# A change to a kernel

A Trainium2 kernel in raw Bass. Each change is traced through the code before it is run; then its result is given, and at the end why.

## The inputs

From the reference program:

~~~python
D_MODEL = 2048
BATCH = 1
SEQ = 256
DEPTH = 1
MIX_WIDTH = D_MODEL
RWKV_WIDTH = MIX_WIDTH // 2
RWKV_HEAD = 64
RWKV_HEADS = RWKV_WIDTH // RWKV_HEAD
DECAY_LORA = 64
AAA_LORA = 64
GATE_LORA = 160
RWKV_LN_EPS = 64e-5
ATT_WIDTH = MIX_WIDTH - RWKV_WIDTH
ATT_HEAD = 128
ATT_HEADS = ATT_WIDTH // ATT_HEAD
ATT_KV_HEADS = 2
IDX_HEADS = 16
IDX_HEAD = 64
TOPK_MAX = 256
Q_BLOCK = 128
ROPE_THETA = 500000.0
N_MEM = 256
CROSS_HEADS = 4
CROSS_HEAD = 128
D_FF = 4 * D_MODEL
NORM_EPS = 1e-5
RWKV_SPLITS = (RWKV_WIDTH, RWKV_WIDTH, RWKV_WIDTH, DECAY_LORA, AAA_LORA, GATE_LORA)
ATT_SPLITS = (ATT_WIDTH, ATT_KV_HEADS * ATT_HEAD, ATT_KV_HEADS * ATT_HEAD,
              IDX_HEADS * IDX_HEAD, IDX_HEAD, IDX_HEADS)
RWKV_COLS = sum(RWKV_SPLITS)
ATT_COLS = sum(ATT_SPLITS)
IN_COLS = RWKV_COLS + ATT_COLS
GRID_W = 64
CTX_LEN = 256
N_MIXERS = 3
N_MOD = 6
EPS = 1e-6
NEG_INF = -1e30
D_FF_2 = 5632
FFN_CONV = 3
CHUNK = 128
A_WIDTH = 2 * D_MODEL
A_GROUPS = 16
NA_HEADS = 16
def setup_inputs(seed=0):
    out = dict(first_inputs(seed))
    for name, value in second_inputs(seed + 1).items():
        if name != "x":
            out[name + "_2"] = value
    return out
def setup_inputs(seed=0):
    import zlib
    import numpy as np
    out = dict(_drawn_inputs(seed))
    spreads = {}
    factors = {'a0': 3.11,
     'k_k': 3.615,
     'lnx_w': 5.928,
     'lnx_b': 6.297,
     'norm_cross': 8.0,
     'norm_mem': 8.0,
     'norm_mlp': 7.546,
     'ffn_conv_b_2': 5.219}
    for name, (base, spread) in spreads.items():
        noise = np.random.default_rng([zlib.crc32(name.encode()), seed]).standard_normal(out[name].shape)
        drawn = base * np.exp(spread * noise) if base else spread * noise
        out[name] = jnp.asarray(drawn.astype(out[name].dtype))
    for name, factor in factors.items():
        out[name] = (out[name] * factor).astype(out[name].dtype)
    return out
~~~

## The kernel

This version passes the check below. Parts that the changes do not touch are left out, as marked.

~~~python
from contextlib import ExitStack
import numpy as np
import concourse.bass as bass
from concourse import mybir
F32 = mybir.dt.float32
F32R = mybir.dt.float32r
I32 = mybir.dt.int32
U8 = mybir.dt.uint8
ALU = mybir.AluOpType
ACT = mybir.ActivationFunctionType
AX_X = mybir.AxisListType.X
P = 128
T = 256
D = 2048
DC = D // P
# ... lines 16 to 20 left out
AWC = 4096 // P
RING = 4
SLOT = 1024
EPS_1 = 1e-5
EPS_2 = 1e-6
EPS_HEAD = 64e-5
THETA = 500000.0
ATT_SCALE = 128 ** -0.5
# ... lines 29 to 34 stand in the diff
                  ("norm_g0", DC), ("norm_g1", DC), ("final_g", DC), ("c", DC), ("ada_b", 96), ("g_v", AWC),
                  ("conv", FF2C * 8), ("mu", 27), ("w0", RWT), ("a0", RWT), ("k_k", RWT), ("k_a", RWT),
                  ("r_k", RWT), ("lnx_w", RWT), ("lnx_b", RWT), ("inv_freq", 2), ("i64", CH),
                  ("omu", 27)]:
    COL[_name] = _n
    _n += _w
NPAR = _n
NT = 48
# ... lines 43 to 46 left out
TW = T + 1
C_ID, C_ONES, C_BLK1, C_BLK64, C_ROPE, C_ROPEI, C_DUP, C_DUPR = range(8)
class Steps:
    def __init__(self, sems, names):
        self.sems, self.names, self.next = sems, names.split(), [0] * len(sems)
    def wait(self, eng, g, i, name):
        eng.wait_ge(self.sems[g], len(self.names) * i + self.names.index(name) + 1)
# ... lines 54 to 57 left out
def make_mixers(nc, at, sem, A, K, e):
    proj, par, col, one, ps, ident, act_in = (e[x] for x in "proj par col one ps ident act_in".split())
    apart = e["apart"]
# ... lines 61 to 79 left out
    def temps(name, shape, early, early_stride, late, late_stride):
        first, rest = lane(name + "_", shape, early, early_stride), lane(name, shape, late, late_stride)
# ... lines 82 to 173 left out
    def gpsimd(pool):
        k = [0]
        def link(ins):
            ins.then_inc(tab_p, 1)
            k[0] += 1
            pool.wait_ge(tab_p, k[0])
# ... lines 180 to 213 left out
    def bank(i, g, what):
        return ps[:, BANKS[i > 0][what](g), :]
# ... lines 216 to 377 left out
        def d(name, ins, chain=False):
# ... lines 379 to 456 left out
        def jd(name, ins, chain=False):
# ... lines 458 to 572 left out
    def pd(dve, i, g, name, ins, chain=False):
# ... lines 574 to 612 left out
            pd(dve, i, g, "at", dve.scalar_tensor_tensor(chunks(ar[q][:, 0, :]), chunks(kk[i][g][:, :]), -1.0, e1[q][:, :, 0:CH],
                                                    ALU.mult, ALU.mult))
# ... lines 615 to 625 left out
        def cd(i, g, name, ins, chain=False):
# ... lines 627 to 699 left out
                cd(i, g, "lo", dve.tensor_tensor(act_in[:, n, T:2 * T], yq[g][:, :], act_in[:, n, 0:T].bitcast(F32),
                                                 ALU.subtract))
# ... lines 702 to 723 left out
        def hd_(name, ins, chain=False):
# ... lines 725 to 804 left out
    def tensor(pe):
# ... lines 806 to 864 left out
        def applied(i):
# ... lines 866 to 885 left out
            for g in lanes:
                for c in range(3):
                    o, b = rows(c % 2), c // 2
                    bank = 4 * g + (0 if c == 1 else 3)
# ... lines 890 to 998 left out
def schedule(loop, iters, lens, split, evac, primed=False, ahead=None, aside=None, tail_first=False):
    S, R = sum(lens), RING + 1
    due, end = {}, 0
    for g, ln in enumerate(lens):
        end += ln
        for t in range(4):
            due.setdefault(max(R, end + 1 + (t * ln) // 8), []).append((g, t))
    assert max(due) < S + R
    for p in range(RING if primed else 0, R):
        split(0, p)
    def body(i, last):
        for p in range(R, S + R):
            if p < S:
                split(i, p)
            elif not last:
                split(i + 1, p - S)
            elif ahead and p - S < RING and not tail_first:
                ahead(0, p - S)
            for g, t in due.get(p, ()):
                evac(i, g, t)
            if aside:
                aside(i, p)
        if last and ahead and tail_first:
            for p in range(RING):
                ahead(0, p)
    loop(iters, body)
def looped(eng):
    def loop(iters, body):
# ... lines 1027 to 1031 left out
def unrolled(iters, body):
# ... lines 1033 to 1036 left out
def staged(t, *stages):
    for s, f in enumerate(stages):
        if t >= s and f:
            f(t - s)
    if t == 3:
        for q in range(1, len(stages)):
            for s in range(q, len(stages)):
                if stages[s]:
                    stages[s](3 - (s - q))
class Lin:
    def __init__(self, n0, g0, lens, iters):
        self.n0, self.g0, self.lens, self.iters, self.S = n0, g0, lens, iters, sum(lens)
        self.ends = [sum(lens[:k + 1]) for k in range(len(lens))]
        assert n0 % RING == 0 and self.S % RING == 0 and (iters == 1 or len(lens) % 2 == 0)
    def slot(self, i, p):
        return self.n0 + i * self.S + p
    def group(self, i, g):
        return self.g0 + i * len(self.lens) + g
    def tile(self, i, g, t):
        return 4 * self.group(i, g) + t
    def bank(self, g, t):
        return 4 * ((self.g0 + g) % 2) + t
def build(nc, A, out):
# ... lines 1060 to 1062 left out
    def sems(names):
        return [sem(x) for x in names.split()]
# ... lines 1065 to 1067 left out
    K = 1024
    def at(name, shape, off, dt=F32, end=None):
        size = 4
        for d in shape[1:]:
            size *= d
        assert off + size <= (room if end is None else end), (name, off, size)
        return nc.alloc_sbuf_tensor_at(name, shape, dt, offset=base + off)
    O_RAW, O_HI, O_LO, O_XN, O_ACT, O_P = 16 * K, 32 * K, 48 * K, 64 * K, 96 * K, 128 * K
    O_KV = O_P + (NT * TW * 4 + 31) // 32 * 32
    O_ADA = O_KV + 8 * K
    O_PAR = O_ADA + 8 * K
    O_TMP = O_PAR + (NPAR * 4 + 31) // 32 * 32
    h = at("h", [P, DC, T], 0)
    raw = at("raw", [P, RING, SLOT], O_RAW)
    whi = at("whi", [P, RING, SLOT], O_HI, F32R)
    wlo = at("wlo", [P, RING, SLOT], O_LO, F32R)
    xn = at("xn", [P, DC, 2 * T], O_XN, F32R)
    act_in = at("act_in", [P, DC, 2 * T], O_ACT, F32R)
# ... lines 1086 to 1090 left out
    tt = at("tt", [P, 4, T], O_TMP + 4 * K)
    ss = at("ss", [P, T], O_TMP + 8 * K)
    rstd = at("rstd", [P, T], O_TMP + 9 * K)
    half_x, root, rstd2 = hl[:, 0, :], hl[:, 1, :], hl[:, 2, :]
    ident = at("ident", [P, P], O_TMP + 10 * K)
# ... lines 1096 to 1107 left out
    sx = at("sx", [P, 2, 2, T], O_P + 40 * K)
    pxt = at("pxt", [P, 2, 4, P], O_P + 44 * K)
    stx = at("stx", [P, 4, 4], O_PAR + 4 * (COL["spare"]))
    tg = at("tg", [P, 4, T], O_P + 32 * K)
    sg = at("sg", [P, T], O_P + 36 * K)
# ... lines 1113 to 1123 stand in the diff
    ps = ctx.enter_context(nc.psum_tensor("ps", [P, 8, 512], F32))
    def col(name, j=0, n=1):
        c = COL[name] + j
        return par[:, bass.ds(c, n)] if not isinstance(c, int) else par[:, c:c + n]
    def one(x):
        return x.rearrange("p a c -> p (a c)")
    L, n, g = {}, 0, 0
    for name, it, lens in [("w_in", 6, [8, 8]), ("mix_out", 1, [8] * 4), ("kv", 1, [8, 8]), ("q", 1, [8]),
                           ("o", 1, [2] * 4), ("mlp", 4, [8] * 8), ("a_v", 4, [8, 8]), ("a_uo", 2, [8] * 8),
                           ("ffn", 2, [8] * 12), ("ffn_tail", 1, [8] * 6 + [6] * 4)]:
        L[name] = Lin(n, g, lens, it)
        n += it * sum(lens)
        g += it * len(lens)
    NSLOT = n
# ... lines 1138 to 1144 stand in the diff
    hi_done, lo_done, slot_used, tile_done, hl_done, evac_done = sems(
        "hi_done lo_done slot_used tile_done hl_done evac_done")
    ada_sum, ada_red, row_done, mod_done = sems("ada_sum ada_red row_done mod_done")
    par_in, const_in, mem_in, mix_in, out_in = sems("par_in const_in mem_in mix_in out_in")
    sq_done, ss_done, stat_done, rt_done, rs_done, rstd_done = sems(
        "sq_done ss_done stat_done rt_done rs_done rstd_done")
    rs2_done, xp_done, xh_done, xn_ready = sems("rs2_done xp_done xh_done xn_ready")
    h_sum, r_done, ah_done, ai_ready, g_done, v_done = sems("h_sum r_done ah_done ai_ready g_done v_done")
    cols_zero, silu_done, h_normed, fin_done = sems("cols_zero silu_done h_normed fin_done")
    x_t, x_a, x_d = sems("x_t x_a x_d")
# ... lines 1155 to 1163 stand in the diff
    XP = {nm: 16 * k for k, nm in enumerate(["mix", "mem", "cross", "mlp", "g0", "g1"])}
    HS = {"mix_out": (0, "cross"), "o": (16, "mlp"), "mlp": (32, "final"), "a_uo": (96, "g1"),
          "ffn": (128, "out"), "ffn_tail": (160, "out")}
    SQ_AT = {"mix_out": SQ["cross"][0], "o": SQ["mlp"][0], "mlp": SQ["final"][0], "a_uo": SQ["g1"][0],
             "ffn": SQ["out"][0], "ffn_tail": SQ["out"][0]}
    def sums_h(nm, i):
        return nm != "ffn" and isinstance(i, int) and i == L[nm].iters - 1
    AI = {"mlp": 0, "a_uo": 64, "ffn": 96, "ffn_tail": 128}
    def apart(eng):
        eng.nop(nofuse=True)
    mixer = make_mixers(nc, at, sem, A, K, dict(O_HI=O_HI, O_ACT=O_ACT, O_KV=O_KV, proj=proj, par=par,
                                                col=col, one=one, ps=ps, ident=ident, act_in=act_in,
                                                evac_done=evac_done, apart=apart, memx=memx, mem_in=mem_in, par_in=par_in,
# ... lines 1177 to 1188 stand in the diff
    def tile_wait(eng, lin, i, g, t):
        if t < 3:
            eng.wait_ge(tile_done, 3 * lin.group(i, g) + t + 1)
        else:
            eng.wait_ge(slot_used, lin.slot(i, lin.ends[g]) + RING)
# ... lines 1194 to 1241 left out
    def cross_tensor(pe):
# ... lines 1243 to 1257 left out
        for k in range(4):
# ... lines 1259 to 1267 left out
            if k >= 2:
                XD.wait(pe, 0, 0, f"lo{k - 2}")
            for m in range(2):
                ins = pe.matmul(ps[:, 4 * (k % 2) + 2, 0:T], vx[:, k, m, :],
                                pxt[:, k % 2, 2 * m:2 * m + 2, :].rearrange("p a b -> p (a b)"),
                                start=m == 0, stop=m == 1)
# ... lines 1274 to 1338 stand in the diff
        for q in range(4):
            sp.dma_start(h[:, 4 * q:4 * q + 4, :], A["xT"][:, 4 * q:4 * q + 4, :]).then_inc(x_in[q], 16)
        def load(n, r):
            sp.wait_ge(lo_done, n + 1)
            sp.dma_start(raw[:, r, :], A["stream"][bass.ds(n, 1), :, :].rearrange("a p c -> (a p) c"))\
              .then_inc(w_landed[r], 16)
        def load_ada(m, r):
            sp.wait_ge(ada_sum, 2 * m + 1)
            sp.dma_start(ada_land[r], A["ada"][bass.ds(m, 1), :, :].rearrange("a p c -> (a p) c"))\
              .then_inc(ada_landed[r], 16)
        def stream(n0, n1):
            with sp.Fori(0, (n1 - n0) // 4) as q:
                for r in range(4):
                    load(n0 + 4 * q + r, r)
        first = L["mix_out"].n0
        stream(0, first)
        mixer["sync"](sp)
# ... lines 1356 to 1377 stand in the diff
            sp.dma_start(out[:, 4 * q:4 * q + 4, :], fin[:, 4 * q:4 * q + 4, :]).then_inc(out_in, 16)
        sp.wait_ge(out_in, 64)
    @block.gpsimd
    def _(pool):
        pool.memset(proj[:, :, 0:1], 0.0).then_inc(cols_zero, 1)
# ... lines 1383 to 1386 left out
        def sum_squares(nm, part=None):
            n0 = SQ[nm][0]
            if NORM[nm] > 0 and nm != "mem":
                pool.wait_ge(stat_done, 1 if nm == "cross" else NORM[nm])
            if nm == "mem":
                pool.wait_ge(stat_done, 1)
                pool.sem_inc(ss_done, 1)
            for m in range(*SQ[nm]) if part is None else part:
                q, two = m - n0, nm == "final"
                pool.wait_ge(sq_done, m + 1)
                if m:
                    pool.wait_ge(ss_done, m)
                acc, new, first = (ssm, sqm[:, q % 4, :], q == 0) if nm == "mem" else (ss, tt[:, q % 4, :], q == 0)
                if two:
                    acc, new, first = (sg, tg[:, q // 2 % 4, :], q == 1) if q % 2 else (ss, tt[:, q // 2 % 4, :], q == 0)
                if first:
                    pool.tensor_copy(acc[:, :], new).then_inc(ss_done, 1)
                else:
                    pool.tensor_tensor(acc[:, :], acc[:, :], new, ALU.add).then_inc(ss_done, 1)
# ... lines 1406 to 1412 stand in the diff
        act.dma_start(par[:, :], A["par"]).then_inc(par_in, 16)
        act.dma_start(ident[:, :], A["const"][:, C_ID, :]).then_inc(const_in, 16)
        act.dma_start(ones[:, :], A["const"][:, C_ONES, :]).then_inc(const_in, 16)
        mixer["loads"](act)
        loop = looped(act)
        def split(lin):
            def f(i, p):
                r = p % RING
                act.wait_ge(w_landed[r], 16 * (lin.n0 // 4 + i * (lin.S // 4) + p // 4 + 1))
                act.wait_ge(slot_used, lin.slot(i, p) + 1)
                act.activation(whi[:, r, :], raw[:, r, :], ACT.Copy).then_inc(hi_done, 1)
            return f
        def half(lin, i, g, t):
            tile_wait(act, lin, i, g, t)
            act.wait_ge(evac_done, lin.tile(i, g, t) + 5)
            act.activation(hl[:, t, :], ps[:, lin.bank(g, t), T:2 * T], ACT.Copy).then_inc(hl_done, 1)
        def squares(src, dst, n0, chunks=range(DC)):
            for j in chunks:
                if j >= 4:
                    act.wait_ge(ss_done, n0 + j - 3)
                act.activation(dst[:, j % 4, :], src[:, j, :], ACT.Square).then_inc(sq_done, 1)
        def norm(nm):
            y, x = (nx[:, 1, :], nx[:, 0, :]) if nm in ("mem", "cross") else (root, half_x)
            act.wait_ge(rt_done, NORM[nm] + 1)
            act.activation(y, x, ACT.Sqrt, scale=-2.0).then_inc(rs_done, 1)
        def prepare(nm, shift=None, chunks=range(DC)):
            dst, x = act_in if nm == "cross" else xn, sqm if nm == "mem" else tt
            for j in chunks:
                act.wait_ge(xp_done, XP[nm] + j + 1)
                b = zero[:, :] if shift is None else mod[:, shift + j:shift + j + 1]
                act.activation(dst[:, j, 0:T], x[:, j % 4, :], ACT.Identity, bias=b).then_inc(xh_done, 1)
        def residual(nm, i, down):
            def f(g):
                def q(t):
# ... lines 1447 to 1450 left out
                    act.activation(tt[:, t, :], h[:, j, :], ACT.Square).then_inc(sq_done, 1)
                    if nm == "mlp":
                        if j >= 4:
                            act.wait_ge(ss_done, SQ_AT[nm] + 2 * (j - 4) + 2)
                        act.activation(tg[:, t, :], h[:, j, :], ACT.Square, scale=col("norm_final", j)).then_inc(sq_done, 1)
                return q
            return f
        def high(nm, i, m):
            act.wait_ge(r_done, AI[nm] + 16 * i + m + 1)
# ... lines 1460 to 1466 stand in the diff
            squares(h, tt, 0, range(4 * q, 4 * q + 4))
        for p in range(RING):
            split(L["w_in"])(0, p)
        act.wait_ge(par_in, 16)
        act.wait_ge(cols_zero, 2)
        act.activation(silu_c[:, :], col("c", 0, DC), ACT.Silu).then_inc(silu_done, 1)
        norm("mix")
        prepare("mix")
        def w_in(lin, i, g, t):
            def before(t):
                j = 8 * i + 4 * g + t
                if j in MIXED:
# ... lines 1479 to 1481 left out
                    act.wait_ge(evac_done, lin.tile(i, g, t) + 9)
# ... lines 1483 to 1485 left out
        def index(i, p):
            n = 16 * i + p
            if n == 6:
                mixer["rope_loads"](act)
            if n == 20:
                mixer["lora_act"](act)
            if n == 60:
                mixer["late_loads"](act)
            mixer["index_scalar"](act, n)
# ... lines 1495 to 1518 left out
        def mlp(lin, i, g, t):
# ... lines 1520 to 1523 left out
        run("mlp", mlp)
        def rows(nm, sums, n):
            act.wait_ge(ada_red, 1 if nm == "g0" else 3)
            act.activation(sums[0:n, 0, :], ps[0:n, red_bank[nm], :], ACT.Copy).then_inc(row_done, 1)
        norm("final")
# ... lines 1529 to 1554 stand in the diff
                staged(t, lambda t: half(lin, i, g, t), residual("a_uo", i, 4)(g))
        run("a_uo", a_uo)
        norm("g1")
        rows("g1", adb, 8)
        prepare("g1", 48)
        def ffn(nm, up):
            def f(lin, i, g, t):
# ... lines 1562 to 1564 left out
                def middle(t):
                    act.wait_ge(evac_done, lin.tile(i, g, t) + 9)
# ... lines 1567 to 1576 left out
                def hi(t):
# ... lines 1578 to 1585 left out
    def _(dve):
        dve.sem_inc(lo_done, RING)
        dve.sem_inc(evac_done, 8)
        dve.sem_inc(ada_sum, 7)
        loop = looped(dve)
        def split(lin):
            def f(i, p):
                r = p % RING
                n = lin.slot(i, p)
                dve.wait_ge(hi_done, n + 1)
# ... lines 1596 to 1608 stand in the diff
                    s = silu_c[:, 2 * (m % 8) + c:2 * (m % 8) + c + 1]
                    if m % 8 == 0 and c == 0:
                        ins = dve.tensor_scalar(dst, w, s, None, ALU.mult)
                    else:
                        dve.wait_ge(ada_sum, 2 * n + c + 7)
                        ins = dve.scalar_tensor_tensor(dst, w, s, dst, ALU.mult, ALU.add)
                    ins.then_inc(ada_sum, 1)
            return f
        def add(lin, i, g, t, dst):
            dve.wait_ge(hl_done, lin.tile(i, g, t) + 1)
            dve.tensor_tensor(dst, ps[:, lin.bank(g, t), 0:T], hl[:, t, :], ALU.add).then_inc(evac_done, 1)
        def norm(nm, eps, width=D):
            dve.wait_ge(stat_done, NORM[nm] + (2 if nm == "final" else 1))
            b = stat_bank[nm]
            if nm in norm_after:
                dve.wait_ge(evac_done, 8 + 4 * norm_after[nm])
            m = [4 * NORM[nm] + (nm not in ("mix", "mem", "cross", "mlp", "final"))]
            y = rstd[:, :] if nm != "g0" else rstd2
            half_x, root = (nx[:, 0, :], nx[:, 1, :]) if nm in ("mem", "cross") else (hl[:, 0, :], hl[:, 1, :])
            def link(ins):
                ins.then_inc(rstd_done, 1)
                m[0] += 1
                dve.wait_ge(rstd_done, m[0])
            if nm == "g0":
                m[0] -= 1
                link(dve.tensor_tensor(root, rstd[:, :], rstd[:, :], ALU.mult))
                dve.tensor_tensor(half_x, ps[:, b, T:2 * T], root, ALU.mult).then_inc(rs2_done, 1)
                dve.wait_ge(rs2_done, 1)
                dve.tensor_scalar(half_x, half_x, -0.5 / width, -0.5 * eps, ALU.mult, ALU.add).then_inc(rt_done, 1)
            else:
                dve.tensor_scalar(half_x, ps[:, b, 0:T], -0.5 / width, -0.5 * eps, ALU.mult, ALU.add).then_inc(rt_done, 1)
            dve.wait_ge(rs_done, NORM[nm] + 1)
            link(dve.reciprocal(y, root))
            link(dve.tensor_tensor(root, y, y, ALU.mult))
            link(dve.tensor_tensor(root, root, half_x, ALU.mult))
            link(dve.scalar_tensor_tensor(y, root, 1.5, y, ALU.add, ALU.mult))
        def prepare(nm, src, gain, shift=None, chunks=range(DC)):
# ... lines 1646 to 1666 left out
        def residual(nm, i, down, gate=None):
            def f(g):
                def q(t):
                    m = 4 * (g - down) + t
                    if not sums_h(nm, i):
                        dve.wait_ge(ss_done, SQ_AT[nm])
                    elif nm == "mlp":
                        dve.wait_ge(ss_done, SQ_AT[nm] + max(0, 2 * (m - 4) + 2))
                    else:
                        dve.wait_ge(ss_done, SQ_AT[nm] + max(0, m - 3))
                    add(L[nm], i, g, t, tt[:, t, :])
                    dve.wait_ge(evac_done, L[nm].tile(i, g, t) + 9)
# ... lines 1679 to 1684 left out
                return q
            return f
        def low(nm, i, m):
            dve.wait_ge(ah_done, AI[nm] + 16 * i + m + 1)
            dve.tensor_tensor(act_in[:, m, T:2 * T], tt[:, m % 4, :], act_in[:, m, 0:T].bitcast(F32), ALU.subtract)\
# ... lines 1690 to 1696 stand in the diff
        dve.wait_ge(par_in, 16)
        for p in range(RING):
            split(L["w_in"])(0, p)
        norm("mix", EPS_1)
        prepare("mix", h, lambda j: col("norm_mix", j))
        dve.wait_ge(silu_done, 1)
        dve.wait_ge(cols_zero, 2)
        dve.tensor_scalar(col("omu", 0, 27), col("mu", 0, 27), -1.0, 1.0, ALU.mult, ALU.add).then_inc(omu_done, 1)
        dve.wait_ge(omu_done, 1)
        def w_in(lin, i, g, t):
            def mix(t):
                j = 8 * i + 4 * g + t
                if j in MIXED:
                    dve.wait_ge(mb_done, MIXED.index(j) + 1)
                    x = proj[:, j, 1:TW]
                    dve.scalar_tensor_tensor(x, x, col("omu", mu_of(j)), tt[:, MIXED.index(j) % 4, :], ALU.mult, ALU.add)\
                       .then_inc(sh_done, 1)
# ... lines 1714 to 1737 left out
        def mlp(lin, i, g, t):
            def up(t):
                m = 4 * g + t
                dve.wait_ge(ss_done, SQ_AT["mlp"])
                add(lin, i, g, t, tt[:, t, :])
                dve.wait_ge(evac_done, lin.tile(i, g, t) + 9)
# ... lines 1744 to 1752 left out
        def modulation(q0, n, gain, nm):
            dve.tensor_tensor(mod[:, q0:q0 + n].rearrange("p (a t) -> p a t", t=4),
                              ps[:, red_bank[nm], 0:n].rearrange("p (t a) -> p a t", t=4),
                              col("ada_b", q0, n).rearrange("p (a t) -> p a t", t=4), ALU.add).then_inc(mod_done, 1)
            k = 1 if nm == "g0" else 3
            dve.wait_ge(mod_done, k)
            dst = 96 if nm == "g0" else 96 + DC
            dve.scalar_tensor_tensor(mod[:, dst:dst + DC], mod[:, gain:gain + DC], 1.0, col("norm_" + nm, 0, DC),
                                     ALU.add, ALU.mult).then_inc(mod_done, 1)
            dve.wait_ge(mod_done, k + 1)
# ... lines 1763 to 1776 stand in the diff
                add(lin, i, g, t, tt[:, t, :])
# ... lines 1778 to 1790 stand in the diff
        prepare("g1", h, lambda j: mod[:, 96 + DC + j:97 + DC + j], 48)
        dve.memset(zc[:, :, 0:1], 0.0).then_inc(pads, 1)
        dve.memset(zc[:, :, T + 1:T + 2], 0.0).then_inc(pads, 1)
        dve.wait_ge(pads, 2)
        def ffn(nm, up):
            def f(lin, i, g, t):
# ... lines 1797 to 1818 left out
                def lo(t):
# ... lines 1820 to 1830 left out
    def _(pe):
        pe.sem_inc(slot_used, RING)
        def group(lin, i, g, x, ready, aside=None):
            p0 = lin.ends[g] - lin.lens[g]
            for s in range(lin.lens[g]):
                r = (p0 + s) % RING
                if aside:
                    aside(g, s)
                pe.wait_ge(lo_done, lin.slot(i, p0 + s) + 1 + RING)
                for c in range(2):
                    kc = 2 * s + c
                    first, last = kc == 0, kc == 2 * lin.lens[g] - 1
                    if ready:
                        pe.wait_ge(ready[0], ready[1] + kc + 1)
                    for t in range(4):
                        if first:
                            pe.wait_ge(evac_done, lin.tile(i, g, t) + 1)
                        b = lin.bank(g, t)
                        w = slice(c * 512 + t * P, c * 512 + (t + 1) * P)
                        if not last:
                            pe.matmul(ps[:, b, :], whi[:, r, w], x[:, kc, :], start=first, stop=False)
                        ins = pe.matmul(ps[:, b, 0:T], wlo[:, r, w], x[:, kc, 0:T], start=False, stop=False)
                        if last:
                            ins = pe.matmul(ps[:, b, :], whi[:, r, w], x[:, kc, :], start=False, stop=True)
# ... lines 1855 to 1871 stand in the diff
            if after is not None:
                pe.wait_ge(evac_done, 4 * after + 1)
            pe.matmul(ps[:, b, 0:T], ones[:, :], (ssm if nm == "mem" else ss)[:, :], start=True, stop=True).then_inc(stat_done, 1)
        pe.wait_ge(const_in, 32)
        pe.wait_ge(cols_zero, 5)
        for j in range(DC):
            pe.wait_ge(sq_done, j + 1)
            pe.matmul(ps[:, stat_bank["mix"], 0:T], ones[:, :], tt[:, j % 4, :], start=j == 0, stop=j == DC - 1)\
              .then_inc(stat_done if j == DC - 1 else ss_done, 1)
        lin = L["w_in"]
# ... lines 1882 to 1886 left out
        pe.wait_ge(mixer["lo"], mixer["lo_all"])
        def mem_norm(g, s):
            if (g, s) == (1, 6):
                stat("mem", L["mix_out"].group(0, 2))
            if (g, s) == (2, 0):
                pe.wait_ge(rt_done, NORM["mem"] + 1)
# ... lines 1893 to 1907 left out
        def reduce_modulation(nm, after, sums, n, part):
            b = red_bank[nm]
            pe.wait_ge(evac_done, 4 * after + 2)
            for a in part:
                pe.wait_ge(ada_sum, 7 + 2 * ((0 if nm == "g0" else ADA_MLP) + 8 * a + 8))
# ... lines 1913 to 1915 left out
        def turn_modulation(nm, sums, n):
            pe.wait_ge(row_done, 1 if nm == "g0" else 2)
            for t in range(4):
                ins = pe.transpose(ps[:, red_bank[nm], t * n:(t + 1) * n], sums[0:n, 0, t * P:(t + 1) * P], ident[0:n, 0:n])
            ins.then_inc(ada_red, 1)
        reduce_modulation("g0", L["a_v"].g0, ada, 16, range(5))
        stat("final", L["a_v"].g0)
# ... lines 1923 to 1937 stand in the diff
        turn_modulation("g1", adb, 8)
        run("ffn", lambda g: xn if g < 8 else act_in,
            lambda i, g: {0: (xn_ready, XP["g1"]), 8: (ai_ready, AI["ffn"] + 16 * i)}.get(g))
        run("ffn_tail", lambda g: xn if g < 6 else act_in,
# ... lines 1942 to 1958 left out
def _arrays(x):
    f = {k: np.asarray(v) for k, v in x.items()}
    w_in = f["w_in"][0]
    lo = 3072
# ... lines 1963 to 1985 left out
    stream = np.concatenate(s, 0)
# ... lines 1987 to 2006 left out
    for q, (width, half) in enumerate(((128, 16), (64, 8))):
# ... lines 2008 to 2048 left out
def kernel(**inputs):
# ... lines 2050 to 2053 left out
    A = {k: nc.dram_tensor(f"in_{k}", v.shape, mybir.dt.from_np(v.dtype), kind="ExternalInput").ap()
# ... lines 2055 to 2060 left out
~~~

## The check

Each version is built for the chip and then run in the instruction-level simulator with its race detector on. The run must end, and the outputs must be finite and agree with the reference within bounds. A version can fail by a data race, a semaphore race, a deadlock, NaN or inf, wrong values, a read of memory that it has not written, or a refusal by the build. The simulator fills memory that was never written with NaN and refuses most reads of bytes that still belong to an earlier tile.

## Change 1, to the kernel above

~~~diff
--- before.py
+++ after.py
@@ -29,6 +29,7 @@
 IDX_SCALE = 16 ** -0.5 * 64 ** -0.5
 ADA_MLP = 128
 ADA_UO = 64
+ADA_V = 32
 COL = {}
 _n = 0
 for _name, _w in [("spare", 24), ("norm_mix", DC), ("norm_cross", DC), ("norm_mem", DC), ("norm_mlp", DC), ("norm_final", DC),
@@ -1113,11 +1114,12 @@
     adaq = at("adaq", [P, 2, SLOT], O_KV)
     adb = at("adb", [P, 8, 512], O_P + 32 * K)
     ada_land = [adaw[:, 0, :], adaw[:, 1, :], adaq[:, 0, :], adaq[:, 1, :]]
+    vtk = at("vtk", [P, AWC // 2, 2, T], O_P)
     vmix = at("vmix", [P, AWC, T], O_P)
-    vstat = [at(f"vstat{r}", [P, 2, T], (O_P + 32 * K, O_ADA)[r // 2] + 2 * K * (r % 2)) for r in range(4)]
-    vtok = [at(f"vtok{r}", [P, 4, P], (O_P + 36 * K, O_ADA + 4 * K)[r // 2] + 2 * K * (r % 2)) for r in range(4)]
-    wst = at("wst", [P, 16, P], O_P + 40 * K, end=O_KV)
-    bsb = at("bsb", [P, 16, P], O_KV)
+    wst = [at("wst0", [P, 16, P], O_ACT + 16 * K), at("wst1", [P, 16, P], O_ACT + 8 * K)]
+    bsb = at("bsb", [P, 16, P], O_ACT + 24 * K)
+    ssq = at("ssq", [P, 2, 8], O_TMP + 11 * K + 736)
+    avs = at("avs", [P, 8, 2], O_PAR + 4 * (COL["spare"]))
     zc = at("zc", [P, 4, T + 2], O_P)
     yc = at("yc", [P, 4, T], O_P + 8 * K)
     fin = at("fin", [P, DC, T], O_P + 16 * K)
@@ -1138,7 +1140,7 @@
     MEM_AT, CROSS_AT = 18, 11
     AHEAD = {"mix_out": "kv", "kv": "q", "q": "o", "o": "mlp", "mlp": "a_v", "a_v": "a_uo", "a_uo": "ffn",
              "ffn": "ffn_tail"}
-    TAIL_FIRST = ("q", "o", "mlp", "a_v", "a_uo")
+    TAIL_FIRST = ("q", "o", "mlp", "a_uo")
     w_landed = [sem(f"w_landed{r}") for r in range(RING)]
     x_in = [sem(f"x_in{q}") for q in range(4)]
     ada_landed = [sem(f"ada_landed{r}") for r in range(4)]
@@ -1155,9 +1157,9 @@
     mb_done, sh_done, omu_done = sems("mb_done sh_done omu_done")
     m_t, m_a, m_d = sems("m_t m_a m_d")
     y_done, y_sum, s_done, pads = sems("y_done y_sum s_done pads")
-    NORM = {nm: k for k, nm in enumerate(["mix", "mem", "cross", "mlp", "final", "g0", "av", "g1", "out"])}
+    NORM = {nm: k for k, nm in enumerate(["mix", "mem", "cross", "mlp", "final", "g0", "g1", "out"])}
     SQ, k = {}, 0
-    for nm, c in [("mix", 16), ("mem", 16), ("cross", 16), ("mlp", 16), ("final", 32), ("av", 32), ("g1", 16),
+    for nm, c in [("mix", 16), ("mem", 16), ("cross", 16), ("mlp", 16), ("final", 32), ("g1", 16),
                   ("out", 16)]:
         SQ[nm] = (k, k + c)
         k += c
@@ -1177,12 +1179,12 @@
                                                 O_HL=O_TMP, O_RAW=O_RAW, O_ADA=O_ADA, xn_ready=xn_ready, sh_done=sh_done,
                                                 p_done=8 + 4 * 12))
     stat_bank = {nm: L[ph].bank(0, 0) for nm, ph in [("mix", "w_in"),
-                                                     ("mlp", "mlp"), ("final", "a_v"), ("g0", "a_v"), ("av", "a_uo"),
+                                                     ("mlp", "mlp"), ("final", "a_v"), ("g0", "a_v"),
                                                      ("g1", "ffn")]}
     stat_bank["mem"], stat_bank["cross"] = L["mix_out"].bank(2, 0), L["kv"].bank(1, 0)
     stat_bank["out"] = L["ffn_tail"].bank(10, 0)
     norm_after = {"mlp": L["mlp"].g0, "final": L["a_v"].g0,
-                  "g0": L["a_v"].g0, "av": L["a_uo"].g0, "g1": L["ffn"].g0, "out": L["ffn_tail"].g0 + 10}
+                  "g0": L["a_v"].g0, "g1": L["ffn"].g0, "out": L["ffn_tail"].g0 + 10}
     red_bank = {"g0": stat_bank["final"] + 1, "g1": stat_bank["g1"] + 1}
     FT = {"ffn": 0, "ffn_tail": 64}
     FC = {"ffn": 0, "ffn_tail": 32}
@@ -1274,65 +1276,65 @@
             XT.done(ins, 0, f"o{k}")
             if k < 2:
                 scores(k + 2)
-    ML = range(4)
-    scaled, turn, turned, mixed, shaped = (sems(" ".join(f"{x}{r}" for r in ML))
-                                           for x in ("scaled", "turn", "turned", "mixed", "shaped"))
-    def mixing_scalar(act):
-        with act.Fori(0, 4) as i:
-            for r in ML:
-                act.wait_ge(turn[r], i + 1)
-                act.activation(vtok[r][:, :, :], ps[:, 2 * r, :].rearrange("p (a b) -> p a b", a=4), ACT.Copy)\
-                   .then_inc(turned[r], 1)
-    def mixing_vector(dve):
-        def scale(i, r):
-            if not (isinstance(i, int) and i == 0):
-                dve.wait_ge(turn[r], i)
-            v = vmix[:, 8 * i + 2 * r:8 * i + 2 * r + 2, :] if isinstance(i, int) else vmix[:, bass.ds(8 * i + 2 * r, 2), :]
-            dve.tensor_tensor(vstat[r][:, :, :], v, rstd[:, :].unsqueeze(1).to_broadcast([P, 2, T]), ALU.mult)\
-               .then_inc(scaled[r], 1)
-        def shape(i, r):
-            dve.wait_ge(mixed[r], i + 1)
+    v_summed, v_root, v_scaled, w_scaled, mixed, shaped = sems("v_summed v_root v_scaled w_scaled mixed shaped")
+    uo = L["a_uo"]
+    MIX_AT = [(0, 3), (0, 5), (0, 7), (1, 3)]
+    def mix_bank(k):
+        return uo.bank(1 if k < 3 else 0, 0)
+    def rstd_scalar(act):
+        act.wait_ge(v_summed, 2)
+        act.activation(avs[:, 2, :], avs[:, 1, :], ACT.Sqrt, scale=-2.0).then_inc(v_root, 1)
+        act.wait_ge(v_summed, 6)
+        act.wait_ge(mix_in, 32)
+        for k in range(4):
+            w = slice(4 * k, 4 * k + 4)
+            act.activation(wst[0][:, w, :], wst[1][:, w, :], ACT.Copy, scale=avs[:, 3, 0:1]).then_inc(w_scaled, 1)
+    def rstd_vector(dve):
+        n = [0]
+        def link(ins):
+            ins.then_inc(v_summed, 1)
+            n[0] += 1
+            dve.wait_ge(v_summed, n[0])
+        total, half_x, root, y, y2 = (avs[:, k, :] for k in range(5))
+        dve.wait_ge(v_done, 16)
+        link(dve.tensor_reduce(total, ssq[:, :, :], AX_X, ALU.add))
+        link(dve.tensor_scalar(half_x, total, -0.5 / 4096, -0.5 * EPS_2, ALU.mult, ALU.add))
+        dve.wait_ge(v_root, 1)
+        link(dve.reciprocal(y, root))
+        link(dve.tensor_tensor(y2, y, y, ALU.mult))
+        link(dve.tensor_tensor(y2, y2, half_x, ALU.mult))
+        link(dve.scalar_tensor_tensor(y, y2, 1.5, y, ALU.add, ALU.mult))
+        dve.wait_ge(mix_in, 32)
+        for k in range(4):
+            w = wst[1][:, 4 * k:4 * k + 4, :]
+            dve.wait_ge(w_scaled, k + 1)
+            dve.tensor_scalar(w, w, y[:, 1:2], None, ALU.mult).then_inc(v_scaled, 1)
+    def shape(dve, k):
+        for gr in range(4 * k, 4 * k + 4):
+            dve.wait_ge(mixed, gr + 1)
             for q in range(2):
                 dve.scalar_tensor_tensor(
-                    vmix[:, bass.ds(8 * i + 2 * r + q, 1), :].rearrange("p a (n t) -> p (a n) t", n=2),
-                    ps[:, 2 * r + 1, q * T:(q + 1) * T].rearrange("p (n t) -> p n t", n=2),
-                    col("g_v", 8 * i + 2 * r + q),
-                    bsb[:, bass.ds(4 * i + r, 1), :].to_broadcast([P, 2, P]), ALU.mult, ALU.add).then_inc(shaped[r], 1)
-        for r in ML:
-            dve.sem_inc(shaped[r], 2)
-        for r in ML:
-            scale(0, r)
-        with dve.Fori(0, 3) as i:
-            for r in ML:
-                scale(i + 1, r)
-                shape(i, r)
-        for r in ML:
-            shape(3, r)
-        for r in ML:
-            dve.wait_ge(shaped[r], 2 + 8)
-    def mixing_tensor(pe):
-        def transpose(i, r):
-            pe.wait_ge(scaled[r], i + 1)
+                    vmix[:, 2 * gr + q, :].rearrange("p (n t) -> p n t", n=2),
+                    ps[:, mix_bank(k) + gr % 4, q * T:(q + 1) * T].rearrange("p (n t) -> p n t", n=2),
+                    col("g_v", 2 * gr + q), bsb[:, gr:gr + 1, :].to_broadcast([P, 2, P]), ALU.mult, ALU.add)\
+                   .then_inc(shaped, 1)
+    def mixing(pe, g, s):
+        if (g, s) in ((1, 0), (2, 0)):
+            pe.wait_ge(shaped, (24, 32)[g - 1])
+        if (g, s) not in MIX_AT:
+            return
+        k = MIX_AT.index((g, s))
+        pe.wait_ge(v_scaled, k + 1)
+        if k in (0, 3):
+            pe.wait_ge(evac_done, 8 + 4 * (uo.g0 + k // 3))
+        else:
+            pe.wait_ge(shaped, 8 * k)
+        for gr in range(4 * k, 4 * k + 4):
             for q in range(2):
                 for c in range(2):
-                    ins = pe.transpose(ps[:, 2 * r, (2 * q + c) * P:(2 * q + c + 1) * P],
-                                       vstat[r][:, q, c * P:(c + 1) * P], ident[:, :])
-            ins.then_inc(turn[r], 1)
-        def mix(i, r):
-            pe.wait_ge(shaped[r], 2 * i + 2)
-            pe.wait_ge(turned[r], i + 1)
-            for q in range(4):
-                ins = pe.matmul(ps[:, 2 * r + 1, q * P:(q + 1) * P], vtok[r][:, q, :],
-                                one(wst[:, bass.ds(4 * i + r, 1), :]), start=True, stop=True)
-            ins.then_inc(mixed[r], 1)
-        for r in ML:
-            transpose(0, r)
-        with pe.Fori(0, 3) as i:
-            for r in ML:
-                mix(i, r)
-                transpose(i + 1, r)
-        for r in ML:
-            mix(3, r)
+                    ins = pe.matmul(ps[:, mix_bank(k) + gr % 4, (2 * q + c) * P:(2 * q + c + 1) * P],
+                                    vtk[:, gr, c, q * P:(q + 1) * P], wst[c][:, gr, :], start=True, stop=True)
+            ins.then_inc(mixed, 1)
     block = ctx.enter_context(nc.Block())
     @block.sync
     def _(sp):
@@ -1356,22 +1358,22 @@
         for r in range(RING):
             load(first + r, r)
         sp.wait_ge(mixer["lo"], mixer["lo_all"])
-        def stream_with_ada(lin, m0, count):
+        def stream_with_ada(n0, m0, count):
             with sp.Fori(0, (count - 4) // 4) as q:
                 for r in range(8):
                     if r % 2 == 0:
                         load_ada(m0 + 4 * q + r // 2, r // 2)
-                    load(lin.n0 + 4 + 8 * q + r, r % 4)
+                    load(n0 + 4 + 8 * q + r, r % 4)
             for r in range(4):
                 load_ada(m0 + count - 4 + r, r)
-                load(lin.n0 + 2 * count - 4 + r, r)
-        mlp, uo = L["mlp"], L["a_uo"]
+                load(n0 + 2 * count - 4 + r, r)
+        mlp, a_v, uo = L["mlp"], L["a_v"], L["a_uo"]
         stream(first + 4, mlp.n0 + 4)
-        stream_with_ada(mlp, 0, ADA_MLP)
-        stream(L["a_v"].n0, uo.n0 + 4)
-        for r in ML:
-            sp.wait_ge(shaped[r], 2 + 8)
-        stream_with_ada(uo, ADA_MLP, ADA_UO)
+        stream_with_ada(mlp.n0, 0, ADA_MLP)
+        stream(a_v.n0, a_v.n0 + 4)
+        stream_with_ada(a_v.n0, ADA_MLP, ADA_V)
+        stream(uo.n0, uo.n0 + 68)
+        stream_with_ada(uo.n0 + 64, ADA_MLP + ADA_V, ADA_V)
         stream(L["ffn"].n0, NSLOT)
         for q in range(4):
             sp.wait_ge(fin_done, 4 * q + 4)
@@ -1406,7 +1408,7 @@
         mixer["gpsimd"](pool)
         sum_squares("mem")
         sum_squares("cross")
-        for nm in ("mlp", "final", "av", "g1", "out"):
+        for nm in ("mlp", "final", "g1", "out"):
             sum_squares(nm)
     @block.scalar
     def _(act):
@@ -1460,7 +1462,7 @@
             act.activation(act_in[:, m, 0:T], tt[:, m % 4, :], ACT.Copy).then_inc(ah_done, 1)
         def run(nm, evac, aside=None):
             lin = L[nm]
-            schedule(unrolled if nm == "w_in" else loop, lin.iters, lin.lens, split(lin), lambda i, g, t: evac(lin, i, g, t),
+            schedule(unrolled if nm in ("w_in", "a_v", "a_uo") else loop, lin.iters, lin.lens, split(lin), lambda i, g, t: evac(lin, i, g, t),
                      nm == "w_in" or nm in AHEAD.values(), split(L[AHEAD[nm]]) if nm in AHEAD else None, aside, nm in TAIL_FIRST)
         for q in range(4):
             act.wait_ge(x_in[q], 16)
@@ -1529,26 +1531,31 @@
         norm("g0")
         rows("g0", ada, 16)
         act.wait_ge(mod_done, 1)
-        act.dma_start(wst[:, :, :], A["wsT"]).then_inc(mix_in, 16)
+        act.dma_start(wst[1][:, :, :], A["wsT"]).then_inc(mix_in, 16)
         act.dma_start(bsb[:, :, :], A["bsb"]).then_inc(mix_in, 16)
         prepare("g0", 0)
-        def a_v(lin, i, g, t):
-            def gelu(t):
-                m = 8 * i + 4 * g + t
-                act.wait_ge(evac_done, lin.tile(i, g, t) + 9)
-                apart(act)
-                act.activation(one(vmix[:, bass.ds(m, 1), :]), tt[:, t, :], ACT.Gelu_apprx_tanh).then_inc(v_done, 1)
-                act.wait_ge(v_done, m + 1)
-                apart(act)
-                act.activation(tt[:, t, :], one(vmix[:, bass.ds(m, 1), :]), ACT.Square).then_inc(sq_done, 1)
-            staged(t, lambda t: half(lin, i, g, t), gelu)
+        def a_v(lin, i, g, b):
+            if b > 1:
+                return
+            o = 2 * i + g
+            if b == 0:
+                act.wait_ge(tile_done, 3 * lin.group(i, g) + 3)
+            else:
+                act.wait_ge(slot_used, lin.slot(i, lin.ends[g]) + RING)
+            v = vtk[:, 2 * o:2 * o + 2, b, :]
+            act.activation(v, ps[:, lin.bank(g, 2 * b), :].rearrange("p (a c) -> p a c", a=2), ACT.Gelu_apprx_tanh)\
+               .then_inc(evac_done, 2)
+            act.wait_ge(evac_done, lin.tile(i, g, 2 * b + 1) + 9)
+            act.activation(tt[:, 2 * b:2 * b + 2, :], v, ACT.Square, accum_out=ssq[:, b, o:o + 1]).then_inc(v_done, 1)
         run("a_v", a_v)
-        norm("av")
-        mixing_scalar(act)
+        act.sem_inc(hl_done, 32)
+        rstd_scalar(act)
         def a_uo(lin, i, g, t):
             def gelu(t):
                 act.wait_ge(evac_done, lin.tile(i, g, t) + 9)
                 act.activation(tt[:, t, :], tt[:, t, :], ACT.Gelu_apprx_tanh).then_inc(g_done, 1)
+            if (i, g, t) == (0, 1, 0):
+                act.wait_ge(mixed, 16)
             if g < 4:
                 staged(t, lambda t: half(lin, i, g, t), gelu, lambda t: high("a_uo", i, 4 * g + t))
             else:
@@ -1596,13 +1603,13 @@
                 dve.tensor_tensor(wlo[:, r, :], raw[:, r, :], whi[:, r, :].bitcast(F32), ALU.subtract)\
                    .then_inc(lo_done, 1)
             return f
-        def sum_ada(sums, n0):
+        def sum_ada(sums, n0, per=32):
             def f(i, p):
                 if p % 2 == 0:
                     return
                 m = (p - 5) // 2
-                n, a = n0 + 32 * i + m, 4 * i + m // 8
-                dve.wait_ge(ada_landed[m % 4], 4 * n0 + 128 * i + 16 * (m // 4) + 16)
+                n, a = n0 + per * i + m, per // 8 * i + m // 8
+                dve.wait_ge(ada_landed[m % 4], 4 * n0 + 4 * per * i + 16 * (m // 4) + 16)
                 for c in range(2):
                     dst = sums[:, a, :] if isinstance(a, int) else one(sums[:, bass.ds(a, 1), :])
                     w = ada_land[m % 4][:, c * 512:(c + 1) * 512]
@@ -1690,7 +1697,7 @@
                .then_inc(ai_ready, 1)
         def run(nm, evac, aside=None):
             lin = L[nm]
-            schedule(unrolled if nm == "w_in" else loop, lin.iters, lin.lens, split(lin), lambda i, g, t: evac(lin, i, g, t),
+            schedule(unrolled if nm in ("w_in", "a_v", "a_uo") else loop, lin.iters, lin.lens, split(lin), lambda i, g, t: evac(lin, i, g, t),
                      nm == "w_in" or nm in AHEAD.values(), split(L[AHEAD[nm]]) if nm in AHEAD else None, aside, nm in TAIL_FIRST)
         for q in range(4):
             dve.wait_ge(x_in[q], 16)
@@ -1763,14 +1770,8 @@
         dve.wait_ge(ada_red, 2)
         modulation(0, 64, 16, "g0")
         prepare("g0", h, lambda j: mod[:, 96 + j:97 + j], 0)
-        def a_v(lin, i, g, t):
-            dve.wait_ge(ss_done, SQ["av"][0] + 8 * i + 4 * g + t - 3)
-            add(lin, i, g, t, tt[:, t, :])
-        run("a_v", a_v)
-        norm("av", EPS_2, 4096)
-        dve.wait_ge(v_done, 32)
-        dve.wait_ge(mix_in, 32)
-        mixing_vector(dve)
+        run("a_v", lambda lin, i, g, t: None, sum_ada(adb, ADA_MLP, 8))
+        rstd_vector(dve)
         def a_uo(lin, i, g, t):
             def u(t):
                 dve.wait_ge(ss_done, SQ_AT["a_uo"])
@@ -1778,13 +1779,20 @@
             def times_s(t):
                 m = 4 * g + t
                 dve.wait_ge(g_done, 16 * i + m + 1)
+                dve.wait_ge(shaped, 16 * i + m + 1)
                 v = vmix[:, 16 * i + m, :] if isinstance(i, int) else one(vmix[:, bass.ds(16 * i + m, 1), :])
                 dve.tensor_tensor(tt[:, t, :], tt[:, t, :], v, ALU.mult).then_inc(r_done, 1)
             if g < 4:
                 staged(t, u, times_s, lambda t: low("a_uo", i, 4 * g + t))
             else:
                 residual("a_uo", i, 4, 32)(g)(t)
-        run("a_uo", a_uo, sum_ada(adb, ADA_MLP))
+        def beside(i, p):
+            if i == 1:
+                sum_ada(adb, ADA_MLP)(i, p)
+            for k, (g, s) in enumerate(MIX_AT):
+                if (i, p) == (0, 8 * g + s + 4):
+                    shape(dve, k)
+        run("a_uo", a_uo, beside)
         norm("g1", EPS_2)
         dve.wait_ge(ada_red, 4)
         modulation(64, 32, 64, "g1")
@@ -1855,17 +1863,36 @@
                             if t < 3:
                                 ins.then_inc(tile_done, 1)
                 ins.then_inc(slot_used, 1)
+        def group_by_token(lin, i, g, ready):
+            p0 = lin.ends[g] - lin.lens[g]
+            for s in range(lin.lens[g]):
+                r = (p0 + s) % RING
+                pe.wait_ge(lo_done, lin.slot(i, p0 + s) + 1 + RING)
+                for c in range(2):
+                    kc = 2 * s + c
+                    first, last = kc == 0, kc == 2 * lin.lens[g] - 1
+                    if ready:
+                        pe.wait_ge(xn_ready, ready + kc + 1)
+                    w = slice(c * 512, (c + 1) * 512)
+                    for b in range(2):
+                        if first:
+                            pe.wait_ge(evac_done, lin.tile(i, g, 2 * b + 1) + 1)
+                        out = ps[:, lin.bank(g, 2 * b), :]
+                        hi, lo = (xn[:, kc, k * T + b * P:k * T + (b + 1) * P] for k in range(2))
+                        pe.matmul(out, hi, whi[:, r, w], start=first, stop=False)
+                        pe.matmul(out, hi, wlo[:, r, w], start=False, stop=False)
+                        ins = pe.matmul(out, lo, whi[:, r, w], start=False, stop=last)
+                        if last and b == 0:
+                            ins.then_inc(tile_done, 3)
+                ins.then_inc(slot_used, 1)
         def run(nm, x, ready, aside=None):
             lin = L[nm]
             def body(i, _):
                 for g in range(len(lin.lens)):
                     xx, rd = (x(g), ready(i, g)) if callable(x) else (x, ready)
                     group(lin, i, g, xx, rd, aside)
-            if lin.iters > 1:
-                with pe.Fori(0, lin.iters) as i:
-                    body(i, False)
-            else:
-                body(0, True)
+            for i in range(lin.iters):
+                body(i, i == lin.iters - 1)
         def stat(nm, after=None):
             b = stat_bank[nm]
             pe.wait_ge(ss_done, SQ[nm][1])
@@ -1923,15 +1950,14 @@
         pe.matmul(ps[:, stat_bank["final"], T:2 * T], ones[:, :], sg[:, :], start=True, stop=True).then_inc(stat_done, 1)
         reduce_modulation("g0", L["a_v"].g0, ada, 16, range(5, 16))
         turn_modulation("g0", ada, 16)
-        run("a_v", xn, (xn_ready, XP["g0"]))
-        stat("av", L["a_uo"].g0)
-        pe.wait_ge(mix_in, 32)
-        pe.wait_ge(evac_done, 8 + 4 * L["a_uo"].g0)
-        mixing_tensor(pe)
-        for r in ML:
-            pe.wait_ge(shaped[r], 2 + 8)
-        run("a_uo", lambda g: xn if g < 4 else act_in,
-            lambda i, g: {4: (ai_ready, AI["a_uo"] + 16 * i)}.get(g))
+        lin = L["a_v"]
+        for i in range(lin.iters):
+            for g in range(2):
+                group_by_token(lin, i, g, XP["g0"] if i + g == 0 else None)
+        for i in range(uo.iters):
+            for g in range(8):
+                group(uo, i, g, xn if g < 4 else act_in, (ai_ready, AI["a_uo"] + 16 * i) if g == 4 else None,
+                      (lambda g, s: mixing(pe, g, s)) if i == 0 else None)
         reduce_modulation("g1", L["ffn"].g0, adb, 8, range(4))
         stat("g1", L["ffn"].g0)
         reduce_modulation("g1", L["ffn"].g0, adb, 8, range(4, 8))
~~~

### Trace

1. The diff, hunk by hunk.
- `ADA_V = 32` is new.
- Buffers: `vtk` [P,16,2,256] shares O_P with `vmix`. `wst[0]`, `wst[1]` and `bsb` move into `act_in`'s range. `ssq` and `avs` are new, and `vstat` and `vtok` go.
- `a_v` leaves `TAIL_FIRST`. Norm "av", its squares and its bank go.
- `v_summed v_root v_scaled w_scaled mixed shaped` replace the per-lane semaphores. The looped mixing becomes `rstd_scalar`, `rstd_vector`, `shape`, and `mixing` as an `aside` of `a_uo`.
- sync: 32 ada slices travel beside `a_v`, and 32 beside the second trip of `a_uo`.
- gpsimd drops the "av" sums.
- scalar: `a_v` evacuates two token blocks per group, `hl_done` gets +32, and `a_uo` waits `mixed` 16.
- vector: `sum_ada` gains `per`, `times_s` waits `shaped`, and `beside` calls `shape`.
- tensor: `group_by_token`, unrolled loops, and `mixing` in trip 0.

2. Buffers. `vtk` and `vmix` are each 32 KiB. `vtk[:, gr]` and `vmix[:, 2gr:2gr+2]` are the same 2 KiB of a group. `shape` waits `mixed >= gr+1` before it overwrites them, and `mixed` rises on the last of the group's four matmuls. The overlay is ordered. `adb` is O_P+32K to O_P+48K = 49152 bytes, below 48·257·4 = 49344. `wst[1]` covers `act_in` chunks 4 to 7, `wst[0]` 8 to 11, `bsb` 12 to 15. ScalarE's wait `mixed` 16 at (0,1,0) comes before any write of chunk 4. Chunks 12 to 15 are written in group 3, whose `tile_done` follows PE's wait `shaped` 32. `avs` takes 16 of the 24 spare columns. The neighbours of `ssq` in O_TMP are left out.

3. Ada counts. `ADA_MLP` = 128, so each `ada_landed` has 512 from the slices before those of `a_v`. With `per=8`, trip 0 p=5 gives m=0 and waits 528; trip 3 p=19 gives m=7, n=159 and waits 512+96+16+16 = 640, which is 32 slices over four lands. Trip 1 of `a_uo` uses n0+32 = 160, a = 4..7, and first waits 512+128+16 = 656. The counts agree. Sync's weight ranges are a_v.n0+4 to +63, then uo.n0 to +67, then +68 to +127, with no gap.

4. The `a_v` counts. Groups before it: 12+4+2+1+4+32 = 55, so a_v.g0 = 55 and uo.g0 = 63. Each token block adds 2 to `evac_done`, so a group adds 4. The wait `tile(i,g,2b+1)+9` equals 8+4G+2b+2, the count after its own increment. `tile_done` gets 3 per group, which gives 189 at the end of `a_v`. `v_done` ends at 16, the value VectorE waits for. `hl_done` gets 32 at once, replacing the 32 halves removed, so it should stand at 252 for uo tile 252. These close.

5. `rstd_vector` and `rstd_scalar`. VectorE makes `v_summed` 2, ScalarE makes `v_root` 1, and VectorE reaches 6. ScalarE copies wst[1] to wst[0] scaled, raising `w_scaled`, and VectorE then scales wst[1] in place and raises `v_scaled`. No cycle here; both go on to `a_uo`.

6. PSUM in `a_uo`. uo.g0 = 63, so group 0 uses banks 4..7 and group 1 uses banks 0..3. Mixing parts 0 to 2 use 0..3 and part 3 uses 4..7. Part 0 waits `evac_done` 8+4·63 = 260, so all of `a_v` is evacuated. Part 3 waits 264, so uo group 0 is evacuated. The banks are kept apart.

7. Can the interleaving make progress? `MIX_AT` puts parts 0, 1, 2 before PE slots 3, 5, 7 of group 0. Parts 1 and 2 wait `shaped` 8 and 16. Each `shape` raises it by 4·2 = 8. VectorE calls `shape(k)` at `8 * g + s + 4`: p = 7, 9, 11, 15.
- p=7: VectorE's split of slot 7 needs ScalarE's split, which needs PE to have used slot 3. PE does part 0 and slot 3 without `shaped`. `shape(0)` then runs and `shaped` = 8.
- PE passes (0,5) with `shaped` 8, issues part 1, and does slots 5 and 6.
- At (0,7), PE calls `mixing` before the slot and stops at `pe.wait_ge(shaped, 8*k)` with k=2, i.e. 16. Slot 7, the last of group 0, is not issued.

8. What does VectorE do at p=9, where `shape(1)` should supply 16? In `schedule`, group 0 has `end` = 8 and t=0, so `max(R, end + 1 + 0)` = 9: evac (0,0) is due at p=9. The body's order is split, then `for g, t in due.get(p, ())`, then `if aside: aside(i, p)`. So `evac(0,0,0)` precedes `beside(0,9)`.
- The split at p=9 needs slot 5 used, which holds.
- The evac calls `u(0)`, which calls `add(lin, i, g, t, tt[:, t, :])`: `dve.wait_ge(hl_done, lin.tile(i, g, t) + 1)` = 253.
- `hl_done` 253 comes from ScalarE's `half`, which waits in `tile_wait` for `tile_done` >= 3·63+1 = 190.
- `tile_done` 190 is raised by PE only where `last` is true, at kc=15 in slot 7.

9. Could another source break the circle? `shaped` has no `sem_inc` now, and all its increments are in `shape`, on VectorE's own stream behind the blocked wait. `tile_done` is 189 after `a_v`. The +32 on `hl_done` only covers the `a_v` tiles. `mixing` is called before the slot's matmuls, since `if aside: aside(g, s)` stands ahead of the `lo_done` wait. The circle is: PE before slot 7 waits for `shape(1)`; VectorE before `shape(1)` waits for `hl_done` 253; ScalarE waits for `tile_done` 190; PE gives that in slot 7. It does not depend on timing.

10. Is anything met earlier? `group_by_token` reads `xn` as the stationary operand over 128 tokens and writes [128,512], one bank. Its start flag falls on the first product of each bank, and its hi/lo slices match `whi`/`wlo`. The gelu reads PSUM on ScalarE and writes SBUF. Squares into `tt` follow on the same engine, behind its wait on `evac_done` for the gelu's own increment. None of these gives a build refusal or a race from the printed lines. Dropping `a_v` from `TAIL_FIRST` puts ahead splits at p=16..19, which need only the last four `a_v` slots.

11. Weighing. Layout, banks and counts agree where printed. The placement of `shape(1)` behind the first evacuation of group 0, while PE needs it before finishing group 0, is a certain cycle on every schedule. The forecast is a deadlock in the first trip of `a_uo`, with PE held at `shaped` 16, VectorE at `hl_done` 253 and ScalarE at `tile_done` 190.

Verdict before the run: it deadlocks (chance of passing: 3 in 100).

### Result

The version deadlocked.

~~~text
DeadlockException: Deadlock detected!
simulate(): machine quiescent with 50 timeline(s) still parked — deadlock:
  core 0 I-10675: parked on SemWait { wait: SyncWait { sync_type: semaphore, id: 116, ant_name: Some("hl_done"), wait_mode: sem_ge_imm, wait_value: Some(253), wait_reg: None }, receive_overhead_ns: 7 }
  core 0 I-1211: parked on SemWait { wait: SyncWait { sync_type: semaphore, id: 127, ant_name: Some("sq_done"), wait_mode: sem_ge_imm, wait_value: Some(97), wait_reg: None }, receive_overhead_ns: 8 }
  core 0 I-24135: parked on SemWait { wait: SyncWait { sync_type: semaphore, id: 192, ant_name: Some("shaped"), wait_mode: sem_ge_imm, wait_value: Some(16), wait_reg: None }, receive_overhead_ns: 29 }
[cut]
~~~

## Trying a fix

Steps 7 to 9 found this fault. The message shows their VectorE wait, `hl_done` 253, and their PE wait, `shaped` 16; `sq_done` 97 is GpSimd's wait for the later norm "g1". The rest is cut. Parts 0 and 1 must move earlier, so that `shape(1)` precedes p=9.

~~~diff
--- before.py
+++ after.py
@@ -1279,5 +1279,5 @@
     v_summed, v_root, v_scaled, w_scaled, mixed, shaped = sems("v_summed v_root v_scaled w_scaled mixed shaped")
     uo = L["a_uo"]
-    MIX_AT = [(0, 3), (0, 5), (0, 7), (1, 3)]
+    MIX_AT = [(0, 2), (0, 4), (0, 6), (1, 3)]
     def mix_bank(k):
         return uo.bank(1 if k < 3 else 0, 0)
~~~

`shape` now runs at p=6, 8, 10 and 15. The first two precede every evacuation, and their splits need only slots 2 and 4. `shape(2)` needs slot 7, which PE issues before its wait for `shaped` 24; part 3 needs only group 0 evacuated. Banks and counts stay as they were. The remaining risk is a race or wrong values in the mixing or second trip, which the first run never reached. Chance of passing: 77 in 100.

The patched version passed the check.

The pass confirms that the placement of the parts among PE's slots was the only fault the check meets; the patched version was not run on a chip. The patch cures it and keeps the overlap. "Parts 0 and 1 must move earlier" is too strong: part 0 at (0,3) with part 1 at (0,4) gives `shape` at p=7 and 8. Part 3 also waits `v_scaled` 4. The first run did reach parts 0 and 1.

## Why change 1 failed

The deciding rule is the code's: each engine's stream passes its waits in order, and every further increment of `shaped` lay behind the blocked wait. The earlier kernel finished all mixing before `a_uo`, so no evacuation of that phase could stand in front of a shaping step. A chip would hang too; the Trainium skill's page "Debugging Trainium Hangs" names unsatisfiable semaphore waits as a cause.

The trace in hindsight. The forecast before the first run was right. Steps 7 to 9 decided it, and 55, 63, 189, 190, 253 and the due position p=9 all recount correctly. Scalar's wait at `tile_done` 190 is not in the printed part of the message, so it rests on the code. The result settles the doubt of step 9: no other source raised `shaped` to 16. The failing run did not get to the later overlays of step 2, such as chunk 4 of `act_in` against `mixed` 16, nor to the second-trip ada counts of step 3. The patched version ran through both and passed, which agrees with those steps. The place of `ssq` in step 2 rested on left-out lines.

To carry over. When work is interleaved into a software-pipelined loop, write out for each position the order of split, evacuation and aside on the consumer engine, and check that no producer wait needs an aside queued behind a split or an evacuation that itself waits for something the producer gives only after that wait.
